# A change to a kernel

A Trainium2 kernel in raw Bass. Each change is traced through the code before it is run; then its result is given, and at the end why.

## The inputs

From the reference program:

~~~python
D_MODEL = 1024
BATCH = 1
SEQ = 512
DEPTH = 2
GRID_W = 64
CTX_LEN = 256
EPS = 1e-6
A_HEADS = 4
A_QK_DIM = 64
A_V_DIM = 2 * A_QK_DIM
B_HEADS = 8
B_HEAD_DIM = 64
A_Q_W = A_HEADS * 2 * A_QK_DIM
A_V_W = A_HEADS * A_V_DIM
B_W = B_HEADS * B_HEAD_DIM
ATTN_SPLITS = [A_Q_W, 2 * A_Q_W, 2 * A_Q_W + A_V_W, 2 * A_Q_W + A_V_W + B_W, 2 * A_Q_W + A_V_W + 2 * B_W]
ATTN_IN_W = 2 * A_Q_W + A_V_W + 3 * B_W
ATTN_OUT_W = A_V_W + B_W
Q_BLOCK = 128
NA_ROWS = 8
NA_COLS = 16
ROPE_BASE = 10000.0
CHUNK = 128
C_GROUPS = 8
C_WIDTH = D_MODEL
C_GROUP_W = C_WIDTH // C_GROUPS
PEER_HEADS = 8
N_KEYS = 128
N_EXPERTS = N_KEYS * N_KEYS
PEER_KEY_DIM = 256
PEER_HALF = PEER_KEY_DIM // 2
PEER_TOPK = 16
PEER_BLOCK = 128
N_ATTN_LAYERS = (DEPTH + 1) // 2
N_CHUNK_LAYERS = DEPTH // 2
kernel_name = "hybrid_diffattn_natten_chunkgmlp_peer_prefix"
_drawn_inputs = setup_inputs
def setup_inputs(seed: int = 0) -> dict:
    key = jax.random.key(seed)
    ks = jax.random.split(key, 26)
    D = D_MODEL
    La, Lc = N_ATTN_LAYERS, N_CHUNK_LAYERS
    def nrm(k, shape, s):
        return jax.random.normal(k, shape, jnp.float32) * s
    return {
        "x": nrm(ks[0], (BATCH, SEQ, D), 1.0),
        "c": nrm(ks[1], (BATCH, D), 1.0),
        "ctx": nrm(ks[2], (BATCH, CTX_LEN, D), 1.0),
        "c_ctx": nrm(ks[3], (D,), 1.0),
        "w_mod": nrm(ks[4], (DEPTH, D, 6 * D), D ** -0.5),
        "b_mod": nrm(ks[5], (DEPTH, 6 * D), 0.02),
        "attn_w_in": nrm(ks[6], (La, D, ATTN_IN_W), D ** -0.5),
        "attn_w_out": nrm(ks[7], (La, ATTN_OUT_W, D), ATTN_OUT_W ** -0.5),
        "lambda_q1": nrm(ks[8], (La, A_QK_DIM), 0.1),
        "lambda_k1": nrm(ks[9], (La, A_QK_DIM), 0.1),
        "lambda_q2": nrm(ks[10], (La, A_QK_DIM), 0.1),
        "lambda_k2": nrm(ks[11], (La, A_QK_DIM), 0.1),
        "subln_g": 1.0 + nrm(ks[12], (La, A_V_DIM), 0.05),
        "na_rpb": nrm(ks[13], (La, B_HEADS, 2 * NA_ROWS - 1, 2 * NA_COLS - 1), 0.5),
        "chunk_w_in": nrm(ks[14], (Lc, D, 2 * C_WIDTH), D ** -0.5),
        "chunk_b_in": nrm(ks[15], (Lc, 2 * C_WIDTH), 0.02),
        "chunk_ln_g": 1.0 + nrm(ks[16], (Lc, C_WIDTH), 0.05),
        "chunk_ln_b": nrm(ks[17], (Lc, C_WIDTH), 0.02),
        "chunk_w_s": nrm(ks[18], (Lc, C_GROUPS, CHUNK, CHUNK), CHUNK ** -0.5),
        "chunk_b_s": 1.0 + nrm(ks[19], (Lc, C_GROUPS, CHUNK), 0.05),
        "chunk_w_out": nrm(ks[20], (Lc, C_WIDTH, D), C_WIDTH ** -0.5),
        "peer_w_query": nrm(ks[21], (DEPTH, D, PEER_HEADS * PEER_KEY_DIM), D ** -0.5),
        "peer_sub_keys": nrm(ks[22], (DEPTH, PEER_HEADS, 2, N_KEYS, PEER_HALF), PEER_HALF ** -0.5),
        "peer_u": nrm(ks[23], (DEPTH, N_EXPERTS, D), D ** -0.5),
        "peer_v": nrm(ks[24], (DEPTH, N_EXPERTS, D), PEER_HEADS ** -0.5),
        "final_norm_g": 1.0 + nrm(ks[25], (D,), 0.05),
    }
def setup_inputs(seed=0):
    import zlib
    import numpy as np
    out = dict(_drawn_inputs(seed))
    spreads = {}
    factors = {'lambda_k1': 5.891, 'lambda_q2': 6.397, 'chunk_b_in': 3.39, 'chunk_ln_b': 4.607}
    for name, (base, spread) in spreads.items():
        noise = np.random.default_rng([zlib.crc32(name.encode()), seed]).standard_normal(out[name].shape)
        drawn = base * np.exp(spread * noise) if base else spread * noise
        out[name] = jnp.asarray(drawn.astype(out[name].dtype))
    for name, factor in factors.items():
        out[name] = (out[name] * factor).astype(out[name].dtype)
    return out
~~~

## The kernel

This version passes the check below. Parts that the changes do not touch are left out, as marked.

~~~python
import math
from contextlib import ExitStack
import numpy as np
import concourse.bass as bass
from concourse import mybir
F32 = mybir.dt.float32
F32R = mybir.dt.float32r
BF16 = mybir.dt.bfloat16
F16 = mybir.dt.float16
U32 = mybir.dt.uint32
ACT = mybir.ActivationFunctionType
ALU = mybir.AluOpType
AX = mybir.AxisListType.X
P = 128
D = 1024
KT = D // P
T = 512
TT = T // P
TC = 256
TK = T + TC
KK = TK // P
CW = 512
NMOD = 6 * D // CW
GRID_W = 64
NA_ROWS, NA_COLS = 8, 16
HA, HB, DH = 4, 8, 64
QK_SCALE = DH ** -0.5
LAM_INIT = 0.8 - 0.6 * math.exp(-0.3 * 0)
EPS = 1e-6
PH, NKEY, TOPK = 8, 128, 16
HP = 2 * PH
NE = NKEY * NKEY
DEPTH = 2
NEG = -3.0e38
MASKED = -1.0e30
RING = 3
PARTS = 4
# ... lines 38 to 61 left out
GSCALE = float(2 ** 15)
LEAD = 112
GATE_AT = (106, 108, 110)
NPK = PH * TOPK
# ... lines 66 to 71 stand in the diff
def at_least(eng, sem, value):
    if isinstance(value, int) and value <= 0:
        return
    eng.wait_ge(sem, value)
class Chain:
    def __init__(self, eng, sem, start=0):
        self.eng, self.sem, self.n = eng, sem, start
# ... lines 79 to 82 left out
def backbone(nc, a, out):
    with ExitStack() as ctx:
        def sb(name, kib, shape, dt=F32):
            return nc.alloc_sbuf_tensor_at(name, shape, dt, offset=BASE + int(kib * 1024))
        def sem(name):
            return ctx.enter_context(nc.semaphore(name))
        hT = sb("hT", 0, [P, KT, T])
        mods = sb("mods", 16, [P, DEPTH, 6 * KT, 2])
        ones = sb("ones", 16.75, [P, P])
        ident = sb("ident", 17.25, [P, P])
# ... lines 93 to 96 left out
        fing = sb("fing", 19, [P, KT])
# ... lines 98 to 100 left out
        bu = sb("bu", 22, [P, KT])
# ... lines 102 to 107 left out
        ones_row = sb("ones_row", 19.25, [1, P])
# ... lines 109 to 126 left out
        kbT = sb("kbT", 84, [P, HB // 2, TK])
        va = sb("va", 96, [P, KK, CW])
        vb = sb("vb", 108, [P, KK, CW])
        cosT = sb("cosT", 120, [P, T])
        sinT = sb("sinT", 122, [P, T])
        xinhi = sb("xinhi", 166, [P, KT, T], F32R)
        xinlo = sb("xinlo", 24, [P, KT, T], F32R)
        xchi = sb("xchi", 48, [P, KT, TC], F32R)
# ... lines 135 to 150 stand in the diff
        zs = sb("zs", 200.5, [P, 64])
        rz = sb("rz", 200.75, [P, 64])
# ... lines 153 to 224 left out
        Gin = [sb(f"Gin{n}", at, [P, TD]) for n, at in enumerate((186, 204, 96, 97.5))]
# ... lines 226 to 228 left out
        G_dram = [nc.dram_tensor(f"G_scratch{layer}", (NT, P, PD), F32, kind="Internal").ap()
                  for layer in range(DEPTH)]
        GH_dram = [nc.dram_tensor(f"GH_scratch{layer}", (NT, P, P), F32, kind="Internal").ap()
                  for layer in range(DEPTH)]
# ... lines 233 to 242 stand in the diff
        chunks = ([("attn_in", 0, c) for c in range(NIN)] + [("attn_out", 0, c) for c in range(NOUT)]
                  + [("query", 0, c) for c in range(NQ)] + [("gate_in", 0, c) for c in range(NGI)]
                  + [("gate_out", 0, c) for c in range(NOUT)] + [("query", 1, c) for c in range(NQ)])
        W_IN = 0
# ... lines 247 to 253 left out
        slot_of, landed_by, before = [], [], []
        taken = [[] for _ in range(RING + 1)]
        for n, (kind, layer, c) in enumerate(chunks):
# ... lines 257 to 263 left out
        in_evict = []
        IN_BANKS = 6
# ... lines 266 to 269 left out
        def in_job(c, use, bank, operands, shared=None):
# ... lines 271 to 275 left out
        def columns(c, f, x, xl):
            lo = ring_lo[slot_of[W_IN + c]]
# ... lines 278 to 282 left out
        def tokens(c, x, xl, tt):
            lo = ring_lo[slot_of[W_IN + c]]
# ... lines 285 to 289 left out
        for c, (name, dst) in enumerate((("rope", qaT), ("rope", kaT), ("v", va), ("copy", qbT), ("copy", kbT),
                                         ("v", vb))):
            if name == "v":
                for tt in range(KK):
                    x, xl, at = (xinhi, xinlo, tt) if tt < TT else (xchi, xclo, tt - TT)
# ... lines 295 to 312 left out
        ropes = [e[3] for e in in_evict if e[0] == "rope"]
# ... lines 314 to 320 left out
        tab_in = sem("tab_in")
        modall_in = [sem(f"modall_in{c}") for c in range(2 * D // CW)]
# ... lines 323 to 354 left out
        x_scaled = sem("x_scaled")
        x_ready = sem("x_ready")
        proj_mm = sem("proj_mm")
        proj_out = sem("proj_out")
# ... lines 359 to 361 left out
        bias_in = [sem(f"bias_in{n}") for n in range(2)]
        score_mm = sem("score_mm")
# ... lines 364 to 367 left out
        probsT_ready = sem("probsT_ready")
        av_mm = sem("av_mm")
# ... lines 370 to 378 left out
        score_done = sem("score_done")
        S_ready = sem("S_ready")
# ... lines 381 to 387 stand in the diff
        G_zeroed = sem("G_zeroed")
        G_put = [sem(f"G_put{r}") for r in range(TT)]
# ... lines 390 to 447 left out
        units = []
# ... lines 449 to 451 left out
        for h in range(HB // 2):
            for qt in range(TT):
                units.append(("near", h, qt))
        NU = len(units)
        HEAD_END = HA * TT
        K_ORDER = [HA, 0, 1, HA + 1, 2, 3, HA + 2, HA + 3]
        SPLIT_AT = {22: 2, 24: 1, 26: 2, 28: 1, 30: 1}
        MEAN_AT, ROOT_AT, INV_AT = HEAD_END + 1, HEAD_END + 2, HEAD_END + 3
        NORM_AT = {20: 0, 22: 1, 24: 2, 26: 3}
# ... lines 461 to 467 stand in the diff
        NORMS = [(hT, T, xm, 0, sh1, sc1, 0), (ctxT, TC, xc, 0, sh1, sc1, 1), (hT, T, xm, 0, sh2, sc2, 0),
                 (hT, T, xm, 1, sh1, sc1, 0), (hT, T, xm, 1, sh2, sc2, 0), (hT, T, xm, None, None, None, 0)]
        SUMMED = (0, 2, 4, 6)
        POOL_PAIRS = {2: 0, 3: 2, 4: 0, 5: 2}
        def paired(n, j):
            if j < POOL_PAIRS[n]:
                return sq_paired, sum(POOL_PAIRS[w] for w in range(2, n)) + j + 1
# ... lines 475 to 477 left out
        RINV = [rinv, rinvc, rinv, rinv, rinv, rinv]
        NORM_BANK = [6, 6, 0, 2, 0, 2]
        SPLIT_AS = {0: (xinhi, xinlo), 1: (xchi, xclo), 2: (xhi, xlo), 3: (ghi, glo), 4: (xhi, xlo)}
# ... lines 481 to 499 left out
        R_BANK = 6
# ... lines 501 to 515 left out
        def chunk_used(n):
            kind, layer, c = chunks[n]
# ... lines 518 to 528 left out
        def _(sp):
# ... lines 530 to 532 left out
            sp.dma_start(ident[:, :], a["ident"]).then_inc(consts_in, 16)
            def load_chunk(n):
                if before[n] is not None:
                    sp.wait_ge(*chunk_used(before[n]))
                kind, layer, c = chunks[n]
# ... lines 538 to 545 left out
            sp.dma_start(hT[:, :, :], a["xT"].rearrange("(k p) t -> p k t", p=P)).then_inc(h_in, 16)
# ... lines 547 to 551 left out
            def load_mod_part(m):
                if mbefore[m] is not None:
                    sp.wait_ge(mod_read, mbefore[m] - NP1 + 1)
                layer, c, part = m // (PARTS * NMOD), m // PARTS % NMOD, m % PARTS
                rows = KT // PARTS
                sp.dma_start(modw[mslot[m]][:, :, :],
                             a["w_mod"][layer].rearrange("(k p) n -> p k n", p=P)[
                                 :, part * rows:(part + 1) * rows, c * CW:(c + 1) * CW]
                             ).then_inc(mod_in[mslot[m]], 16)
            for m in range(NP1, SOON):
                load_mod_part(m)
# ... lines 563 to 569 stand in the diff
            for _, what, n in sorted(events):
                (load_chunk if what else load_mod_part)(n)
            for n in range(W_OUT, W_OUT + NOUT):
                load_chunk(n)
            def zero_gates(layer, n):
                sp.dma_start(G_dram[layer][n * ZROWS:(n + 1) * ZROWS].rearrange("m p t -> p m t"),
                             zeros[:, :].unsqueeze(1).to_broadcast([P, ZROWS, PD])).then_inc(G_zeroed, 16)
            for h in range(HB // 2):
# ... lines 578 to 586 stand in the diff
                        zero_gates(0, n)
            sp.wait_ge(mix_used, 1)
# ... lines 589 to 684 left out
            for k in range(KT):
                sp.wait_ge(x_scaled, 5 * KT + k + 1)
# ... lines 687 to 689 left out
        def _(act_e):
# ... lines 691 to 705 left out
            def stats(n, while_added=None, while_summed=None):
# ... lines 707 to 709 left out
                for k in range(KT):
# ... lines 711 to 716 left out
                    nc.scalar.activation(squares(n, k), src[:, k, :], ACT.Square).then_inc(sq_ready, 1)
# ... lines 718 to 724 left out
            def shift(n):
                src, width, dst, layer, sh, sc, who = NORMS[n]
                for k in range(KT):
                    act_e.wait_ge(x_scaled, n * KT + k + 1)
                    to = SPLIT_AS[n][0] if n in SPLIT_AS else dst
                    nc.scalar.activation(to[:, k, :], dst[:, k, :], ACT.Identity,
                                         bias=mods[:, layer, sh + k, who:who + 1]).then_inc(x_ready, 1)
            def split_mix(i0, i1):
                for i in range(i0, i1):
# ... lines 734 to 738 left out
                    nc.scalar.copy(mixhi_of(i)[:, :], slots[n][:, mix_row(i), :]).then_inc(mix_hi, 1)
            def row_to_sbuf(n):
                act_e.wait_ge(row_mm, n + 1)
                nc.scalar.copy(modrow[:, n, :], ps[0:2, n, :]).then_inc(row_out, 1)
# ... lines 743 to 752 left out
            def split_in(i):
# ... lines 754 to 758 left out
                nc.scalar.copy(inhi[i % 4][:, :], slots[n][:, i % KT, :]).then_inc(in_hi, 1)
# ... lines 760 to 764 left out
            for i in range(NIN * KT):
                if i % KT == KT - 1:
                    for kind, c, done, dst, bank in in_evict:
                        if c == i // KT:
                            act_e.wait_ge(proj_mm, done)
                            nc.scalar.copy(dst, bank).then_inc(rope_raw if kind == "rope" else proj_out, 1)
# ... lines 771 to 775 left out
            nc.scalar.activation(lamv[:, 2:4], lamv[:, 0:2], ACT.Exp).then_inc(lam_exp, 1)
            def exps(u, m):
                j = 2 * u + m
# ... lines 779 to 792 stand in the diff
                f = h if kind == "diff" else HA + h
                nc.scalar.copy(oT[:, f, qt * P:(qt + 1) * P], o_bank).then_inc(o_out, 1)
                if kind == "diff":
                    at_least(act_e, osum_mm, u - 1)
                    nc.scalar.activation(osq[:, u % 2, :], o_bank, ACT.Square).then_inc(osq_ready, 1)
            done_rows = 0
            def split_rows(n):
                for k in K_ORDER[n:n + 1]:
                    if k < HA:
                        act_e.wait_ge(o_normed, k + 1)
                    else:
                        act_e.wait_ge(o_out, HEAD_END + (k - HA + 1) * TT)
                    nc.scalar.copy(ohi[:, k, :], oT[:, k, :]).then_inc(o_hi, 1)
# ... lines 806 to 821 stand in the diff
                    act_e.wait_ge(oms_ready, 1)
                    nc.scalar.activation(oms[:, 1, :], oms[:, 0, :], ACT.Sqrt).then_inc(orms_ready, 1)
# ... lines 824 to 826 left out
                if u == NU - 3:
                    act_e.wait_ge(av_mm, HEAD_END)
# ... lines 829 to 831 left out
            def split_query(layer, n):
# ... lines 833 to 840 left out
                nc.scalar.copy(qhi_of(layer, n)[:, :, :], ring[slot][:, :, cols]).then_inc(U_hi, 1)
# ... lines 842 to 844 left out
            def peer_route(layer):
# ... lines 846 to 850 left out
                def split_U(m):
                    slot, cols = pair_of(m)
                    act_e.wait_ge(U_in[slot], 16 * sum(w % 3 == slot for w in range(m // 2 + 1))
# ... lines 854 to 858 left out
                    nc.scalar.copy(Uhi[(HP + m) % 3][:, :, :], Uraw[slot][:, :, cols]).then_inc(U_hi, 1)
                queries(layer, NQ1, 6)
                for n in range(HP):
# ... lines 862 to 864 left out
                    nc.scalar.copy(qT[n % 2][:, :], query_bank(n)).then_inc(q_out, 1)
# ... lines 866 to 877 left out
                def gates_out(b):
# ... lines 879 to 881 left out
                    for i in range(2):
# ... lines 883 to 885 left out
                        nc.scalar.activation(G_st[c % 2][:, :, t0:t0 + 4].rearrange("p i t -> p t i"),
                                             hot_bank(half).rearrange("p (t i) -> p t i", t=4), ACT.Copy,
                                             scale=1.0 / GSCALE).then_inc(G_out, 1)
# ... lines 889 to 891 left out
                for m in range(NT):
# ... lines 893 to 897 left out
                    if m in EXP_AT:
                        r = ROUTE[EXP_AT[m]]
                        act_e.wait_ge(gate_logits, layer * TT + EXP_AT[m] + 1)
                        nc.scalar.activation(pick[r][:, 3, :, :], pick[r][:, 3, :, :], ACT.Exp).then_inc(gate_exp, 1)
# ... lines 902 to 908 left out
            def split_V(layer, m):
# ... lines 910 to 912 left out
                nc.scalar.copy(Vhi[m % 3][:, :], Vraw[m % NVRAW][:, :]).then_inc(V_hi, 1)
# ... lines 914 to 923 left out
            def u_out(c):
                for f in range(4 * c, 4 * c + 4):
                    act_e.wait_ge(u_mm, f + 1)
                    nc.scalar.activation(uT[:, f, :], ps[:, f, :], ACT.Gelu_apprx_tanh,
                                         bias=bu[:, f:f + 1]).then_inc(u_gelu, 1)
# ... lines 929 to 947 left out
            for k in range(KT):
                act_e.wait_ge(y_ready, k + 1)
                nc.scalar.copy(yhi[:, k, :], yT[:, k, :]).then_inc(y_hi, 1)
# ... lines 951 to 956 left out
        def _(pe):
# ... lines 958 to 988 left out
            def square_sums(n, j):
                k = SUMMED[j]
                pe.wait_ge(*paired(n, j))
                sums = ps[:, NORM_BANK[n], 0:TT]
# ... lines 993 to 1014 left out
            def rotate(rope):
                pe.wait_ge(rope_raw, rope + 1)
# ... lines 1017 to 1019 left out
            for i in range(NIN * KT):
# ... lines 1021 to 1026 left out
                for job_c, use, bank, operands, shared in in_jobs:
                    if job_c != c:
                        continue
                    if k == 0 and shared != 1 and use >= IN_BANKS:
                        kind, count = bank_user[use - IN_BANKS]
                        pe.wait_ge(rope_raw if kind == "rope" else proj_out, count)
                    if k == 0 and shared == 0:
                        nc.tensor.matmul(ps[:, use % IN_BANKS, :], zero_row[:, :],
                                         zero_row[:, 0:1].to_broadcast([1, T]), start=True, stop=False)
                    for n, (w, x) in enumerate(operands(k)):
                        mm = nc.tensor.matmul(bank, w, x, start=(shared is None and k == 0 and n == 0),
                                              stop=(shared != 0 and k == KT - 1 and n == 2))
                    if k == KT - 1:
                        mm.then_inc(proj_mm, 1)
                if k < KT - 1:
# ... lines 1042 to 1048 stand in the diff
                        modulation(n)
            pe.wait_ge(proj_out, sum(e[0] == "copy" for e in in_evict))
            pe.wait_ge(rope_out, 2 * HA)
            def scores(u):
# ... lines 1053 to 1058 stand in the diff
                        pe.wait_ge(bank_shared, u + 1)
                    mm = nc.tensor.matmul(scores_of(u)[:, m, c0:c1], q[lo:lo + DH, h, qt * P:(qt + 1) * P],
                                          kx[lo:lo + DH, h, c0:c1], start=True, stop=True)
                    if (m, c0) == (1, 0):
                        mm.then_inc(bank_shared, 1)
                mm.then_inc(score_mm, 1)
# ... lines 1065 to 1074 stand in the diff
                pe.wait_ge(probsT_ready, turned_before(u + 1))
                at_least(pe, o_out, u)
                if u == MEAN_AT - 1:
# ... lines 1078 to 1092 stand in the diff
                nc.tensor.matmul(osums[:, u:u + 1], osq[:, u % 2, :], ones[:, 0:1], start=True, stop=True
                                 ).then_inc(osum_mm, 1)
            def spread_roots(u):
                pe.wait_ge(o_out, u - 1)
                pe.wait_ge(spread_ready, NORM_AT[u] + 1)
                nc.tensor.matmul(ps[:, 7, :], ones[:, :], rspread[:, :], start=True, stop=True).then_inc(spread_mm, 1)
# ... lines 1099 to 1116 stand in the diff
            def mix_products(g, ready, count, tile, sem, bias=None, after=None, rounded=None):
                for k in range(KT):
                    pe.wait_ge(mix_split, g * KT + k + 1)
                    if rounded is not None and k < KT - 1:
# ... lines 1121 to 1152 left out
            def tokens_still(hi, lo):
                def tile(g, k, j):
                    rows = slice(j * P, j * P + P)
# ... lines 1156 to 1163 left out
            def peer_route(layer):
# ... lines 1165 to 1172 left out
                def query(n, k, terms=(0, 2, 1)):
                    slot, cols = query_tile(layer, n)
                    hi, lo = qhi_of(layer, n)[:, k, :], ring_lo[slot][:, k, cols]
# ... lines 1176 to 1299 left out
        def _(pool):
# ... lines 1301 to 1323 left out
            def put_gates(layer):
                pool.wait_ge(G_zeroed, 16 * NZERO * (layer + 1))
                for order, h in PUTS:
# ... lines 1327 to 1331 left out
                    for k in range(TOPK):
                        nc.gpsimd.indirect_dma_start(
                            G_dram[layer].rearrange("m p (t o) -> (m p t) o", o=1),
                            bass.IndirectOffsetOnAxis(ap=gidx[r][:, h * TOPK + k:h * TOPK + k + 1], axis=0),
                            pick[r][:, 3, h, k:k + 1], None, compute_op=ALU.add).then_inc(G_put[r], 16)
            def peer_rows(layer):
# ... lines 1338 to 1354 left out
                for p in range(NPK):
                    gather_V(p)
                    if p + TOPK < NPK:
# ... lines 1358 to 1363 stand in the diff
            peer_rows(0)
            mix_rest(2 * KT, 6 * KT + 4)
# ... lines 1366 to 1374 left out
        def _(dve):
            step = Chain(dve, dve_step)
            def modulation(layer, n0, n1, who):
# ... lines 1378 to 1381 left out
                sums = bank[:, col + 2 * n0:col + 2 * n1].rearrange("p (n w) -> p n w", w=2)[:, :, 0:who]
# ... lines 1383 to 1398 left out
            def stats(n):
                width, inv = NORMS[n][1], RINV[n]
# ... lines 1401 to 1413 left out
                nc.vector.reciprocal(inv[:, 0:width], inv[:, 0:width]).then_inc(rinv_ready, 1)
# ... lines 1415 to 1421 left out
            def rest_of_x(n, k, done=xin_split):
                _, _, dst, layer, sh, _, who = NORMS[n]
                hi, lo = SPLIT_AS[n]
# ... lines 1425 to 1429 left out
            def scaled(n):
                src, width, dst, layer, sh, sc, who = NORMS[n]
                if n >= 2:
                    dve.wait_ge(rspread_mm, n - 1)
                    inv = ps[:, R_BANK, :]
                else:
                    dve.wait_ge(rinv_ready, n + 1)
                    inv = RINV[n][:, 0:width]
# ... lines 1438 to 1445 stand in the diff
                    rest_of_x(n, KT - 1, x_split)
            def sum_part(m):
                i, part = m // PARTS, m % PARTS
                if part == 0:
                    at_least(dve, mod_mm, i - 1)
                dve.wait_ge(mod_in[mslot[m]], mlanded[m])
                rows = KT // PARTS
# ... lines 1453 to 1480 left out
            dve.sem_inc(mod_ready, 1)
            for k in range(KT):
                rest_of_x(0, k)
# ... lines 1484 to 1490 stand in the diff
            nc.vector.tensor_scalar(subg8[:, :], sublg[:, :], (1.0 - LAM_INIT) * D, None, ALU.mult
                                    ).then_inc(lam_sum, 1)
            for i in range(NIN * KT):
# ... lines 1494 to 1500 left out
                        sum_part(m)
# ... lines 1502 to 1509 stand in the diff
            dve.wait_ge(rope_out, 2 * HA)
# ... lines 1511 to 1524 stand in the diff
                dve.wait_ge(score_mm, u + 1)
# ... lines 1526 to 1543 stand in the diff
                kind, h, qt = units[u]
                j = 2 * u
                dve.wait_ge(exp_done, j + 2)
                if kind == "diff":
                    step(nc.vector.reciprocal(rz[:, j + 1:j + 2], zs[:, j + 1:j + 2]))
                    step(nc.vector.scalar_tensor_tensor(out=nlr[:, u:u + 1], in0=rz[:, j + 1:j + 2],
                                                        scalar=zs[:, j:j + 1], in1=lamv[:, 5:6],
                                                        op0=ALU.mult, op1=ALU.mult))
                else:
                    step(nc.vector.reciprocal(rz[:, j:j + 2], zs[:, j:j + 2]))
                at_least(dve, probsT_mm, turned_before(u - 1))
                if kind == "diff":
                    to = Abuf[u % 2][:, 0:TK]
                    last = nc.vector.scalar_tensor_tensor(out=to, in0=Ebuf[:, (j + 1) % 4, :], scalar=nlr[:, u:u + 1],
# ... lines 1558 to 1564 stand in the diff
                dve.wait_ge(osum_mm, HEAD_END)
                z0 = zs[:, 0:2 * HEAD_END:2]
                step(nc.vector.scalar_tensor_tensor(out=oms[:, 1, :], in0=z0, scalar=EPS, in1=z0,
                                                    op0=ALU.mult, op1=ALU.mult))
                nc.vector.scalar_tensor_tensor(out=oms[:, 0, :], in0=osums, scalar=float(D // P), in1=oms[:, 1, :],
                                               op0=ALU.mult, op1=ALU.add).then_inc(oms_ready, 1)
# ... lines 1571 to 1575 left out
            def normed(h):
                dve.wait_ge(spread_mm, h + 1)
                nc.vector.scalar_tensor_tensor(out=oT[:, h, :], in0=oT[:, h, :], scalar=subg8[:, :],
                                               in1=ps[:, 7, :], op0=ALU.mult, op1=ALU.mult).then_inc(o_normed, 1)
# ... lines 1580 to 1587 left out
            for u in range(NU):
# ... lines 1589 to 1602 left out
                if u + 2 < NU:
                    maxima(u + 2)
                    ahead = u + 2 + TT - HEAD_END
                    if 0 <= ahead < TT * (HB // 2):
                        masked_bias(ahead // TT, ahead % TT)
            rest_of_rows(KT - 1)
# ... lines 1609 to 1616 stand in the diff
                            join(2 * layer + 2, j)
# ... lines 1618 to 1620 left out
            def peer_route(layer):
# ... lines 1622 to 1626 left out
                def picks(order):
# ... lines 1628 to 1633 left out
                    def top16(rows, vals, ids, src, points):
                        for i in rows:
                            last = nc.vector.max(vals(i)[:, 0:8], src(i))
# ... lines 1637 to 1639 left out
                        for i in rows:
                            last = nc.vector.max_index(ids(i)[:, 0:8], vals(i)[:, 0:8], src(i))
# ... lines 1642 to 1644 left out
                        for i in rows:
                            last = nc.vector.match_replace(src(i), vals(i)[:, 0:8], src(i), NEG)
# ... lines 1647 to 1649 left out
                        for i in rows:
                            last = nc.vector.max(vals(i)[:, 8:16], src(i))
# ... lines 1652 to 1654 left out
                        for i in rows:
                            last = nc.vector.max_index(ids(i)[:, 8:16], vals(i)[:, 8:16], src(i))
# ... lines 1657 to 1662 left out
                    for a0, a1, nb in ((0, FULL, TOPK), (FULL, TOPK, SHORT)):
                        shape = [P, PH, a1 - a0, nb]
                        c0 = 0 if a0 == 0 else FULL * TOPK
                        last = nc.vector.tensor_tensor(
# ... lines 1667 to 1717 left out
                    nc.vector.tensor_scalar(aidx[:, :].rearrange("p (h k) -> p h k", h=PH), key1[:, :, :],
                                            float(T), row_no[:, 0:1], ALU.mult, ALU.add).then_inc(idx_ready, 1)
# ... lines 1720 to 1727 left out
                def turned():
                    dve.wait_ge(pickT_mm, layer + 1)
                    nc.vector.tensor_copy(pickT[:, :, :].rearrange("p n t -> p (n t)"), ps[:, 7, :]
                                          ).then_inc(pickT_out, 1)
# ... lines 1732 to 1897 left out
    mask = np.where((key >= first) & (key < first + NA_COLS), 0.0, MASKED).astype(f)
# ... lines 1899 to 1947 left out
~~~

## The check

Each version is built for the chip and then run in the instruction-level simulator with its race detector on. The run must end, and the outputs must be finite and agree with the reference within bounds. A version can fail by a data race, a semaphore race, a deadlock, NaN or inf, wrong values, a read of memory that it has not written, or a refusal by the build. The simulator fills memory that was never written with NaN and refuses most reads of bytes that still belong to an earlier tile.

## Change 1, to the kernel above

~~~diff
--- before.py
+++ after.py
@@ -66,6 +66,16 @@
 SUM_AT = 8
 NVROW = 4
 NVRAW = 5
+BAND = 16
+BANDS = ((0, 24), (8, 40), (24, 56), (40, 64))
+NEAR_W = [(c1 - c0) * NA_ROWS for c0, c1 in BANDS]
+TABLES = (0, 1, 1, 2)
+TABLE_BANDS = (0, 1, 3)
+TABLE_AT = [sum(NEAR_W[j] for j in TABLE_BANDS[:n]) for n in range(len(TABLE_BANDS) + 1)]
+MASK_AT = [at // NA_ROWS for at in TABLE_AT]
+TABLE_PARTS = (((0, 0, 24, 0), (1, 8, 32, 0)), ((1, 0, 8, 24), (2, 8, 24, 0), (2, 0, 8, 16)))
+NEAR_KEYS = (((0, 192),), ((128, 320), (64, 128)), ((256, 448), (192, 256)), ((384, 512), (320, 384)))
+SIDE_AT = (P, P, P, DH)
 FULL, SHORT = 4, 4
 NCAND = FULL * TOPK + (TOPK - FULL) * SHORT
 BASE = 17408
@@ -135,16 +145,18 @@
         xclo = sb("xclo", 40, [P, KT, TC], F32R)
         inhi = [sb(f"inhi{n}", at, [P, CW], F32R) for n, at in enumerate((124, 126, 202, 204))]
         rot = sb("rot", 132, [P, P])
-        mask = sb("mask", 132.5, [P, GRID_W])
+        mask = sb("mask", 132.5, [P, MASK_AT[-1]])
         ropetmp = sb("ropetmp", 198, [P, T])
         oT = sb("oT", 24, [P, KT, T])
-        btab = [sb(f"btab{n}", at, [P, 2, 16, GRID_W]) for n, at in enumerate((40, 174))]
+        btab = [sb(f"btab{n}", at, [P, 2, TABLE_AT[-1]]) for n, at in enumerate((40, 174))]
+        vmix = [sb(f"vmix{n}", at, [P, CW]) for n, at in enumerate((202, 204))]
+        braw = [sb(f"braw{n}", at, [P, 2, TABLE_AT[-1]]) for n, at in enumerate((45, 168.5))]
         osq = sb("osq", 54, [P, 2, P])
         rspread = sb("rspread", 166, [P, T])
         oms = sb("oms", 168, [P, 2, HA * TT])
         Ebuf = sb("Ebuf", 182, [P, 4, TK])
-        ATbuf = [sb(f"ATbuf{n}", at, [P, 2 * TK]) for n, at in enumerate((120, 48))]
-        Abuf = [sb(f"Abuf{n}", at, [P, 2 * TK]) for n, at in enumerate((126, 194))]
+        ATbuf = [sb(f"ATbuf{n}", at, [P, 2 * T]) for n, at in enumerate((120, 50))]
+        Abuf = [sb(f"Abuf{n}", at, [P, 2 * T]) for n, at in enumerate((126, 194))]
         mxc = sb("mxc", 201.25, [P, 2, 2])
         mx = sb("mx", 200, [P, 64])
         nmx = sb("nmx", 200.25, [P, 64])
@@ -233,10 +245,18 @@
         act_dram = [nc.dram_tensor(f"act_scratch{layer}", (NT, P, T), F32, kind="Internal").ap()
                     for layer in range(DEPTH)]
         ps = ctx.enter_context(nc.psum_tensor("ps", [P, 8, T], F32))
+        def near_scores(u, c0, c1):
+            b = 3 * (u % 2)
+            return ps[:, b:b + 2, c0:c1]
+        def by_row(x):
+            return x.rearrange("p (r c) -> p c r", r=NA_ROWS)
+        def by_column(x):
+            return x.rearrange("p (c r) -> p c r", r=NA_ROWS)
         def scores_of(u):
             b = 3 * (u % 2)
             return ps[:, b:b + 3, :].rearrange("p b n -> p (b n)").rearrange("p (m k) -> p m k", m=2)
-        turned = ps[:, 6, :]
+        def turned(u, n):
+            return ps[:, 6 if n == 0 or units[u][0] == "diff" else 5, :]
         o_bank = ps[:, 7, 0:P]
         osums = ps[:, 7, P:P + HA * TT]
         NIN, NOUT, NQ, NGI = 6, 2, 4, 4
@@ -381,7 +401,7 @@
         gate_logits = sem("gate_logits")
         gate_exp = sem("gate_exp")
         pick_ready = sem("pick_ready")
-        bias_used = sem("bias_used")
+        bias_masked = sem("bias_masked")
         bank_shared = sem("bank_shared")
         H_step = sem("H_step")
         zeros_ready = sem("zeros_ready")
@@ -461,7 +481,14 @@
         def maps(u):
             return 1 if units[u][0] == "diff" else 2
         def pieces(u):
-            return ((0, 4), (4, KK)) if maps(u) == 1 else ((0, 4), (4, 8), (8, 2 * KK))
+            return ((0, 4), (4, KK)) if maps(u) == 1 else ((0, 4), (4, 8))
+        def keys_of(u):
+            return (NEAR_W[units[u][2]] if maps(u) == 2 else T) + TC
+        def blocks(u):
+            if maps(u) == 1:
+                return [b * P for b in range(KK)]
+            w, side = NEAR_W[units[u][2]], SIDE_AT[units[u][2]]
+            return [m * T + at for m in range(2) for at in (0, side, w, w + P)]
         def turned_before(u):
             return sum(len(pieces(w)) for w in range(max(u, 0)))
         sh1, sc1, g1, sh2, sc2, g2 = [KT * n for n in range(6)]
@@ -563,7 +590,7 @@
             load_chunk(W_IN + 1)
             for dst, name in ((cosT, "cosT"), (sinT, "sinT"), (rot, "rot"), (lamin, "lam"), (sublg, "subln_g"),
                               (iota, "iota"), (iota16, "iota16"), (iota8, "iota8"),
-                              (fing, "final_g"), (bu, "bu"), (mask, "mask"), (ones_row, "ones_row")):
+                              (fing, "final_g"), (bu, "bu"), (ones_row, "ones_row")):
                 sp.dma_start(dst[tuple(slice(None) for _ in dst.shape)], a[name]).then_inc(tab_in, 16)
             events = [(KT * (c - 1), 1, c) for c in range(2, NIN)]
             events += [(PART_AT[mbefore[m]], 0, m) for m in range(SOON, PARTS * NCH)]
@@ -578,9 +605,22 @@
                 if h < 2:
                     sp.wait_ge(proj_mm, len(in_jobs))
                 else:
-                    sp.wait_ge(bias_used, h - 1)
-                sp.dma_start(btab[h % 2][:, :, :, :], a["btab"][2 * h:2 * h + 2].rearrange("h p s k -> p h s k")
-                             ).then_inc(bias_in[h % 2], 16)
+                    sp.wait_ge(bias_masked, h - 1)
+                if h == 0:
+                    for n, j in enumerate(TABLE_BANDS):
+                        for r in range(NA_ROWS):
+                            sp.dma_start(mask[r:P:NA_ROWS, MASK_AT[n]:MASK_AT[n + 1]],
+                                         a["mask"][j * BAND:(j + 1) * BAND, BANDS[j][0]:BANDS[j][1]]
+                                         ).then_inc(bias_in[0], 16)
+                for r in range(NA_ROWS):
+                    for n, j in enumerate(TABLE_BANDS):
+                        c0, c1 = BANDS[j]
+                        for m in range(2):
+                            sp.dma_start(
+                                braw[h % 2][r:P:NA_ROWS, m, TABLE_AT[n]:TABLE_AT[n + 1]].rearrange(
+                                    "q (s k) -> q s k", s=NA_ROWS),
+                                a["btab"][2 * h + m, j * BAND:(j + 1) * BAND,
+                                          NA_ROWS - 1 - r:2 * NA_ROWS - 1 - r, c0:c1]).then_inc(bias_in[h % 2], 16)
                 if h == 1:
                     sp.wait_ge(zeros_ready, 1)
                     for n in range(NZERO):
@@ -779,14 +819,17 @@
                 if m == 0:
                     act_e.wait_ge(nmax_ready, u + 1)
                     at_least(act_e, probs_ready, u - 1)
-                nc.scalar.activation(Ebuf[:, j % 4, :], scores_of(u)[:, m, :], ACT.Exp, bias=nmx[:, j:j + 1],
+                n = keys_of(u)
+                raw = scores_of(u)[:, m, :] if maps(u) == 1 else near_scores(u, 0, n)[:, m, :]
+                nc.scalar.activation(Ebuf[:, j % 4, 0:n], raw, ACT.Exp, bias=nmx[:, j:j + 1],
                                      scale=QK_SCALE, accum_out=zs[:, j:j + 1]).then_inc(exp_done, 1)
             def probsT_out(u, n):
                 b0, b1 = pieces(u)[n]
                 act_e.wait_ge(probsT_mm, turned_before(u) + n + 1)
                 if n == 0:
                     at_least(act_e, av_mm, u - 1)
-                nc.scalar.copy(ATbuf[u % 2][:, b0 * P:b1 * P], turned[:, 0:(b1 - b0) * P]).then_inc(probsT_ready, 1)
+                nc.scalar.copy(ATbuf[u % 2][:, b0 * P:b1 * P], turned(u, n)[:, 0:(b1 - b0) * P]
+                               ).then_inc(probsT_ready, 1)
             def outputs(u):
                 kind, h, qt = units[u]
                 act_e.wait_ge(av_mm, u + 1)
@@ -806,16 +849,15 @@
             exps(0, 0)
             exps(0, 1)
             for u in range(NU + 1):
-                if u >= 1:
+                if u >= 1 and maps(u - 1) == 1:
                     probsT_out(u - 1, 1)
                 if u + 1 < NU:
                     exps(u + 1, 0)
-                if u >= 1 and maps(u - 1) == 2:
-                    probsT_out(u - 1, 2)
-                if u + 1 < NU:
                     exps(u + 1, 1)
                 if u < NU:
                     probsT_out(u, 0)
+                if u < NU and maps(u) == 2:
+                    probsT_out(u, 1)
                 if u >= 1:
                     outputs(u - 1)
                 if u == ROOT_AT:
@@ -1042,7 +1084,7 @@
                     mm.then_inc(in_used, 1)
                 if i in ROPE_AT:
                     if ROPE_AT[i] == 0:
-                        pe.wait_ge(tab_in, 16 * 12)
+                        pe.wait_ge(tab_in, 16 * 11)
                     rotate(ROPE_AT[i])
                 for n in range(NFIRST, NCH):
                     if MOD_AT[n] == i:
@@ -1053,6 +1095,20 @@
                 kind, h, qt = units[u]
                 at_least(pe, exp_done, 2 * (u - 1))
                 q, kx = (qaT, kaT) if kind == "diff" else (qbT, kbT)
+                if kind == "near":
+                    w = NEAR_W[qt]
+                    parts, c0 = [], 0
+                    for k0, k1 in NEAR_KEYS[qt] + ((T, TK),):
+                        parts.append((c0, c0 + k1 - k0, k0, k1))
+                        c0 += k1 - k0
+                    for c0, c1, k0, k1 in parts:
+                        for m in range(2):
+                            lo = DH * m
+                            mm = nc.tensor.matmul(near_scores(u, c0, c1)[:, m, :],
+                                                  q[lo:lo + DH, h, qt * P:(qt + 1) * P], kx[lo:lo + DH, h, k0:k1],
+                                                  start=True, stop=True)
+                    mm.then_inc(score_mm, 1)
+                    return
                 for m, c0, c1 in ((0, 0, T), (1, 0, TC), (1, TC, TK), (0, T, TK)):
                     lo = DH * m
                     if (m, c1) == (0, TK):
@@ -1065,10 +1121,10 @@
             def turn(u, n):
                 b0, b1 = pieces(u)[n]
                 pe.wait_ge(probs_ready, u + 1)
-                at_least(pe, probsT_ready, turned_before(u) + n)
-                for b in range(b0, b1):
-                    mm = nc.tensor.transpose(turned[:, (b - b0) * P:(b - b0 + 1) * P],
-                                             Abuf[u % 2][:, b * P:(b + 1) * P], ident[:, :])
+                at_least(pe, probsT_ready, turned_before(u) + n - (1 if u > HEAD_END else 0))
+                for b, at in enumerate(blocks(u)[b0:b1]):
+                    mm = nc.tensor.transpose(turned(u, n)[:, b * P:(b + 1) * P],
+                                             Abuf[u % 2][:, at:at + P], ident[:, :])
                 mm.then_inc(probsT_mm, 1)
             def av(u):
                 kind, h, qt = units[u]
@@ -1078,15 +1134,24 @@
                     pe.wait_ge(oms_ready, 1)
                 if u + 1 in NORM_AT:
                     pe.wait_ge(o_normed, NORM_AT[u + 1] + 1)
+                if kind == "near":
+                    pe.wait_ge(proj_out, sum(e[0] == "copy" for e in in_evict) + 4)
+                    for n in range(4):
+                        if n == 1:
+                            v, p0, p1 = ((vb[:, 1, :], 0, DH), (vmix[0], 0, P), (vmix[1], 0, P), (vb[:, 2, :], DH, P))[qt]
+                        else:
+                            v, p0, p1 = vb[:, {0: qt, 2: TT, 3: TT + 1}[n], :], 0, P
+                        for m in range(2):
+                            b = 4 * m + n
+                            mm = nc.tensor.matmul(o_bank[m * DH:(m + 1) * DH, :],
+                                                  v[p0:p1, (2 * h + m) * DH:(2 * h + m + 1) * DH],
+                                                  ATbuf[u % 2][p0:p1, b * P:(b + 1) * P],
+                                                  start=(n == 0), stop=(n == 3))
+                    mm.then_inc(av_mm, 1)
+                    return
                 for kt in range(KK):
-                    for m in range(maps(u)):
-                        if kind == "diff":
-                            to, v = o_bank, va[:, kt, h * P:(h + 1) * P]
-                        else:
-                            to, v = o_bank[m * DH:(m + 1) * DH, :], vb[:, kt, (2 * h + m) * DH:(2 * h + m + 1) * DH]
-                        b = m * KK + kt
-                        mm = nc.tensor.matmul(to, v, ATbuf[u % 2][:, b * P:(b + 1) * P],
-                                              start=(kt == 0), stop=(kt == KK - 1))
+                    mm = nc.tensor.matmul(o_bank, va[:, kt, h * P:(h + 1) * P], ATbuf[u % 2][:, kt * P:(kt + 1) * P],
+                                          start=(kt == 0), stop=(kt == KK - 1))
                 mm.then_inc(av_mm, 1)
             def square_sum(u):
                 pe.wait_ge(osq_ready, u + 1)
@@ -1099,18 +1164,18 @@
             scores(0)
             scores(1)
             for u in range(NU + 1):
-                if u >= 1:
+                if u >= 1 and maps(u - 1) == 1:
                     turn(u - 1, 1)
                 if u + 2 < NU:
                     scores(u + 2)
-                if u >= 1 and maps(u - 1) == 2:
-                    turn(u - 1, 2)
                 if 2 <= u and u - 2 < HEAD_END:
                     square_sum(u - 2)
                 if u in NORM_AT:
                     spread_roots(u)
                 if u < NU:
                     turn(u, 0)
+                if u < NU and maps(u) == 2:
+                    turn(u, 1)
                 if u >= 1:
                     av(u - 1)
             pe.wait_ge(o_out, NU)
@@ -1358,6 +1423,10 @@
                         gather_act(p + TOPK)
                 for k in SUMMED[0:2]:
                     pair(2 * layer + 3, k)
+            pool.wait_ge(proj_out, sum(e[0] == "copy" for e in in_evict))
+            for n in range(2):
+                nc.gpsimd.tensor_copy(vmix[n][0:DH, :], vb[0:DH, n + 2, :]).then_inc(proj_out, 1)
+                nc.gpsimd.tensor_copy(vmix[n][DH:P, :], vb[DH:P, n, :]).then_inc(proj_out, 1)
             mix_rest(0, 2 * KT)
             peer_rests(0)
             put_gates(0)
@@ -1438,8 +1507,11 @@
                 split = n >= 2 and n in SPLIT_AS
                 for k in range(KT):
                     scale = fing[:, k:k + 1] if sc is None else mods[:, layer, sc + k, who:who + 1]
-                    nc.vector.scalar_tensor_tensor(out=dst[:, k, :], in0=src[:, k, :], scalar=scale,
-                                                   in1=inv, op0=ALU.mult, op1=ALU.mult).then_inc(x_scaled, 1)
+                    to, rows, roots_of = dst[:, k, :], src[:, k, :], inv
+                    if n == 0:
+                        to, rows, roots_of = by_column(to), by_row(rows), by_row(inv)
+                    nc.vector.scalar_tensor_tensor(out=to, in0=rows, scalar=scale,
+                                                   in1=roots_of, op0=ALU.mult, op1=ALU.mult).then_inc(x_scaled, 1)
                     if split and k >= 1:
                         rest_of_x(n, k - 1, x_split)
                 if split:
@@ -1484,7 +1556,7 @@
                 if k % 2 == 1:
                     sum_part(NP1 + k // 2)
             scaled(1)
-            dve.wait_ge(tab_in, 16 * 12)
+            dve.wait_ge(tab_in, 16 * 11)
             step(nc.vector.tensor_tensor(lamtmp[:, :, :], lamin[:, 0:4:2, :], lamin[:, 1:4:2, :], ALU.mult))
             step(nc.vector.tensor_reduce(lamv[:, 0:2], lamtmp[:, :, :], AX, ALU.add))
             nc.vector.memset(zeros[:, :], 0.0).then_inc(zeros_ready, 1)
@@ -1502,8 +1574,10 @@
                 if i - 1 in ROPE_AT:
                     rope = ROPE_AT[i - 1]
                     dve.wait_ge(rope_mm, rope + 1)
-                    step(nc.vector.tensor_tensor(ropetmp[:, :], ps[:, IN_BANKS, :], sinT[:, :], ALU.mult))
-                    step(nc.vector.tensor_tensor(ropes[rope], ropes[rope], cosT[:, :], ALU.mult))
+                    step(nc.vector.tensor_tensor(by_column(ropetmp[:, :]), by_column(ps[:, IN_BANKS, :]),
+                                                 by_row(sinT[:, :]), ALU.mult))
+                    step(nc.vector.tensor_tensor(by_column(ropes[rope]), by_column(ropes[rope]), by_row(cosT[:, :]),
+                                                 ALU.mult))
                     nc.vector.tensor_tensor(ropes[rope], ropes[rope], ropetmp[:, :], ALU.add).then_inc(rope_out, 1)
             modulation(0, g1, 6 * KT, 1)
             modulation(1, 0, 6 * KT, 1)
@@ -1511,14 +1585,23 @@
             dve.wait_ge(lam_exp, 1)
             step(nc.vector.tensor_tensor(lamv[:, 4:5], lamv[:, 3:4], lamv[:, 2:3], ALU.subtract))
             step(nc.vector.tensor_scalar(lamv[:, 5:6], lamv[:, 4:5], -LAM_INIT, None, ALU.add))
-            step(nc.vector.tensor_scalar(mask[:, :], mask[:, :], 1.0 / QK_SCALE, None, ALU.mult))
             def masked_bias(h, part):
                 if part == 0:
-                    dve.wait_ge(bias_in[h % 2], 16 * (h // 2 + 1))
-                table = btab[h % 2][:, :, :, :].rearrange("p h s k -> p (h s) k")[:, 8 * part:8 * (part + 1), :]
-                step(nc.vector.scalar_tensor_tensor(out=table, in0=table, scalar=1.0 / QK_SCALE,
-                                                    in1=mask[:, :].unsqueeze(1).to_broadcast([P, 8, GRID_W]),
-                                                    op0=ALU.mult, op1=ALU.add))
+                    dve.wait_ge(bias_in[h % 2], 16 * NA_ROWS * len(TABLE_BANDS) * (2 * (h // 2 + 1) + 1 - h % 2))
+                if h == 0 and part == 0:
+                    step(nc.vector.tensor_scalar(mask[:, :], mask[:, :], 1.0 / QK_SCALE, None, ALU.mult))
+                for n, c0, c1, to in TABLE_PARTS[part % 2]:
+                    rows = slice(TABLE_AT[n], TABLE_AT[n + 1])
+                    last = nc.vector.scalar_tensor_tensor(
+                        out=by_column(btab[h % 2][:, part // 2, rows])[:, to:to + c1 - c0, :],
+                        in0=by_row(braw[h % 2][:, part // 2, rows])[:, c0:c1, :], scalar=1.0 / QK_SCALE,
+                        in1=mask[:, MASK_AT[n] + c0:MASK_AT[n] + c1].unsqueeze(2).to_broadcast([P, c1 - c0, NA_ROWS]),
+                        op0=ALU.mult, op1=ALU.add)
+                if part < TT - 1:
+                    step(last)
+                else:
+                    last.then_inc(bias_masked, 1)
+                    dve.wait_ge(bias_masked, h + 1)
             def maxima(u):
                 kind, h, qt = units[u]
                 j = 2 * u
@@ -1526,18 +1609,15 @@
                 if kind == "diff":
                     step(nc.vector.tensor_reduce(mx[:, j:j + 2], scores_of(u), AX, ALU.max))
                 else:
-                    step(nc.vector.tensor_reduce(mxc[:, u % 2, :], scores_of(u)[:, :, T:TK], AX, ALU.max))
-                    row = NA_ROWS - 1 - 2 * qt
+                    w, at = NEAR_W[qt], TABLE_AT[TABLES[qt]]
+                    step(nc.vector.tensor_reduce(mxc[:, u % 2, :], near_scores(u, w, w + TC), AX, ALU.max))
                     for m in range(2):
-                        near = scores_of(u)[:, m, 0:T]
+                        near = near_scores(u, 0, w)[:, m, :]
                         last = nc.vector.tensor_tensor_reduce(
-                            out=near, in0=near,
-                            in1=btab[h % 2][:, m, row:row + NA_ROWS, :].rearrange("p r c -> p (r c)"),
+                            out=near, in0=near, in1=btab[h % 2][:, m, at:at + w],
                             scale=1.0, scalar=mxc[:, u % 2, m:m + 1], op0=ALU.add, op1=ALU.max,
                             accum_out=mx[:, j + m:j + m + 1])
                     step(last)
-                    if qt == TT - 1:
-                        dve.sem_inc(bias_used, 1)
                 nc.vector.tensor_scalar(nmx[:, j:j + 2], mx[:, j:j + 2], -QK_SCALE, None,
                                         ALU.mult).then_inc(nmax_ready, 1)
             def probabilities(u):
@@ -1558,7 +1638,8 @@
                                                           in1=Ebuf[:, j % 4, :], op0=ALU.mult, op1=ALU.add)
                 else:
                     for m in range(2):
-                        last = nc.vector.tensor_scalar(Abuf[u % 2][:, m * TK:(m + 1) * TK], Ebuf[:, (j + m) % 4, :],
+                        n = keys_of(u)
+                        last = nc.vector.tensor_scalar(Abuf[u % 2][:, m * T:m * T + n], Ebuf[:, (j + m) % 4, 0:n],
                                                        rz[:, j + m:j + m + 1], None, ALU.mult)
                 last.then_inc(probs_ready, 1)
             def mean_squares():
@@ -1609,8 +1690,10 @@
             def add_projection(layer):
                 for f in range(KT):
                     dve.wait_ge(h_mm, layer * KT + f + 1)
-                    nc.vector.scalar_tensor_tensor(out=hT[:, f, :], in0=ps[:, f, :],
-                                                   scalar=mods[:, layer, g1 + f, 0:1], in1=hT[:, f, :],
+                    sums, rows = ps[:, f, :], hT[:, f, :]
+                    if layer == 0:
+                        sums, rows = by_column(sums), by_row(rows)
+                    nc.vector.scalar_tensor_tensor(out=rows, in0=sums, scalar=mods[:, layer, g1 + f, 0:1], in1=rows,
                                                    op0=ALU.mult, op1=ALU.add).then_inc(h_added, 1)
                     if f == 3:
                         for j in range(2):
~~~

### Trace

1. The hunks, in the diff's order.
- Constants: bands, widths and table offsets for near attention.
- SBUF: `mask` grows to 80 columns, `btab` becomes 5 KiB each at 40 and 174, `vmix` is new at 202 and 204, `braw` is new at 45 and 168.5, `ATbuf` and `Abuf` become 4 KiB.
- PSUM helpers: `near_scores` uses banks 0,1 or 3,4; `turned(u, n)` uses bank 6, or 5 for the second near piece.
- `bias_used` becomes `bias_masked`. `pieces`, `keys_of` and `blocks` are changed or added.
- SP: `mask` leaves `tab_in`; strided mask and `braw` loads count on `bias_in`.
- ACT: `exps`, `probsT_out` and the loop order.
- PE: `tab_in` count 11, near `scores`, `turn`, near `av`, loop order.
- Pool: four `vmix` copies, each adding one to `proj_out`.
- DVE: `scaled(0)` and the rope go to column-major order; `masked_bias`, `maxima` and `probabilities` change; `add_projection(0)` goes back to row order.

2. Sizes. `NEAR_W` = 192, 256, 256, 192. `TABLE_AT` = 0, 192, 448, 640 and `MASK_AT` = 0, 24, 56, 80. `btab` is 2·640·4 = 5120 bytes: 40–45 and 174–179. `braw` takes 45–50 and 168.5–173.5. `ATbuf` takes 120–124 and 50–54, next to `osq` at 54. `Abuf` takes 126–130 and 194–198. `oms` ends at 168.125, and `Ebuf` is 182–194. Among printed attention buffers nothing overlaps. `mask` ends at 132.8125 instead of 132.75. Allocations on lines 153 to 224 and others are left out, so tenants of 168.5–173.5, 202–206 and the 64 bytes after the old mask cannot be checked there.

3. Do the new tenants collide with projection buffers? `braw[0]` covers parts of `xclo` and `xchi`, `braw[1]` part of `xinhi`. SP holds `sp.wait_ge(proj_mm, len(in_jobs))` before h=0, and PE is the last printed reader. `vmix` covers `inhi[2]` and `inhi[3]`. Pool waits for all the copy evictions, whose last ones follow the products of chunk 5. The reads of `inhi` precede that.

4. Token order. `by_row(src)` yields (c, r) and `by_column(dst)` stores at c·8+r, with 8 rows and 64 columns. Rope takes `cosT` and `sinT` by row against data by column, and the final add has both sides at c·8+r. `add_projection(0)` reads PSUM by column and updates `hT` by row. The full attention is indifferent to key order. The two tensor inputs of the rope product are one PSUM and one SBUF operand, so the limit of one PSUM tensor input stated in the Trainium skill, "PSUM — Partial Sum Buffer", holds.

5. Which keys does each block use? The query columns of qt=1 are 16–31, with window starts within 8–24, so band 8–40 covers them. Its keys are 64–320. The score columns are keys 128–320 in 0–192, keys 64–128 in 192–256, context in 256–512. Block 0 is tile 1. Block 1 at 128 holds keys 256–320 on partitions 0–63 and 64–128 on partitions 64–127. `vmix[0]` holds exactly `vb[0:DH, 2]` and `vb[DH:P, 0]`. For qt=2 the same reasoning gives tiles 3 and 1, as `vmix[1]` holds.
For qt=0, block 1 at 128 has keys 128–192 on partitions 0–63, then context that `p1 = DH` leaves out. For qt=3 the side is 64, so keys 320–384 stand at columns 128–192, on partitions 64–127, against `vb[:, 2, :]` from DH. Context blocks start at w and w+128. All reads of `Abuf` end at 448 or 512 per map, which `probabilities` writes.

6. Does the bias match? The old slice began at `NA_ROWS - 1 - 2 * qt`, so for the first 64 rows of `btab` index s is key row − query row + 7. The new load takes s from 7−r to 15−r for query row r: the same relation. Partition r+8i receives query column 16j+i. Destination and source are both [16, 8, width].
Table 1 moves local columns 8–32 to 0 and 0–8 to 24, as the key order of qt=1 and qt=2 needs; interior windows are not clipped, so sharing is valid. Table 2 moves 8–24 to 0 and 0–8 to 16, the order 384–512 then 320–384. Parts 0,1 fill map 0 and parts 2,3 map 1.

7. `bias_in` counts. h=0: 24 mask loads and 48 bias loads, 72·16; the formula gives 16·24·3. h=1: 48·16, formula factor 2. h=2: 120, factor 5. h=3: 96, factor 4. Each wait asks for everything issued so far, so partial completions cannot fill it. SP loads h=2 only after `bias_masked` 1, which DVE gives on its last read of `braw[0]`. Part 0 starts at u=10 and part 3 ends at u=13, before `maxima(16)` at u=14. The table of h+1 is written while h is read, from the other `btab`. `dve.wait_ge(bias_masked, h + 1)` closes the read after write.

8. `tab_in`: the printed list without mask has 11 names, and both printed waits ask for 16·11. Mask is scaled after its own wait, in `h == 0 and part == 0`. Any further wait in omitted lines is unseen.

9. Banks. Near scores of map 0 and map 1, which come from row tiles 0 and 64, land in different banks, so dropping `bank_shared` for near opens no row-tile collision. Columns reach at most 512, one bank. Bank 5: the last diff scores there are unit 15. `turn(16, 1)` waits `probs_ready` 17, which follows `exp_done` 34, hence after ACT's and DVE's reads of unit 15. Odd scores from 17 on use 3 and 4, the even ones 0 and 1.

10. Is the relaxed wait in `turn` sound? `turned_before(16)` = 32. `turn(16,0)` waits 32 and `turn(16,1)` waits 33. `turn(17,0)` waits 33, the copy of (16,0) out of bank 6. `turn(17,1)` waits 34, the copy of (16,1) out of bank 5. `turn(23,0)` waits 45, the copy of (22,0). Each bank is empty before reuse. `ATbuf` is guarded by `av_mm`, `Abuf` by `probsT_mm` at `turned_before(u - 1)`.

11. Could the loops lock? Iteration 16: PE does `turn(15,1)`, `scores(18)` on `exp_done` 34, `square_sum(14)`, `turn(16,0)`, `turn(16,1)`, `av(15)`. ACT does `probsT_out(15,1)`, `exps(17)`, both copies of 16, `outputs(15)`. `exps(17)` needs scores issued at PE's iteration 15, and `exps(16)` ran at ACT's iteration 15. At u=32 only `av(31)` and `outputs(31)` remain. No cycle appears.

12. Near `av`: for qt=3, K=64 at row 64 is a legal start. Both maps use the same row tile at that step and write partitions 0–63 and 64–127 of bank 7, so no two different row tiles of one mode meet there. Each map's first product opens its own quadrants; the second is not cleared by the first. Completed `osums` data stay, as `first_mm` clears bits and not data.

13. `proj_out`: Pool waits for ACT's full count before adding its four, so smaller waits are met by ACT alone, and PE's N+4 needs all of them. Each copy stays within its own partitions. Pool has no PSUM operand. Nothing printed puts a wait on attention ahead of these copies.

14. Weighing. No printed fault is found. The riskiest access is PE's read of `vmix` for qt 1 and 2, closed by `pe.wait_ge(proj_out, ... + 4)`; next is reuse of bank 5, closed by the `turn` wait. What is left is hidden overlap in SBUF at 168.5 or 202, or an unseen wait on a changed semaphore. The forecast is a pass.

Verdict before the run: it passes the check (chance of passing: 79 in 100).

### Result

The version passed the check. It also gave the right result on a Trainium2 chip.

## Why change 1 passed

A near version failed with a data race:

~~~text
PsumBankConflict: PSUM bank conflict (core 0): PE WRITE(ps) and the earlier PE WRITE(ps) both use PSUM bank 7, partitions 0-31, and nothing orders them: the earlier instruction is PE instruction #1339 and engine PE is only synchronized with PE instructions through #1324. PSUM collision: two Tensor Engine matmuls from different row tiles (stationary operands at SBUF partitions 0 and 64, tiling mode 64x64) write the same PSUM bank quadrant (partitions 0-63 and 0-63) without ordering. The PE array runs different row tiles of one tiling mode concurrently; on trn2 this is NRT error 1004 (PSUM_COLLISION) at 4 or more fp32 columns per matmul and silently wrong sums at 1-2 columns.
[cut]
~~~

From that version to this one (the hunks that bear on the fault; 3 others are left out):

~~~diff
--- before.py
+++ after.py
@@ -76,8 +75,6 @@
 MASK_AT = [at // NA_ROWS for at in TABLE_AT]
 TABLE_PARTS = (((0, 0, 24, 0), (1, 8, 32, 0)), ((1, 0, 8, 24), (2, 8, 24, 0), (2, 0, 8, 16)))
-NEAR_KEYS = ([((0, 192),), ((0, 0, P), (128, 0, DH), None)],
-             [((128, 320), (64, 128)), ((0, 0, P), (128, 0, DH), (128, DH, P))],
-             [((256, 448), (192, 256)), ((0, 0, P), (128, 0, DH), (128, DH, P))],
-             [((384, 512), (320, 384)), ((0, 0, P), None, (64, DH, P))])
+NEAR_KEYS = (((0, 192),), ((128, 320), (64, 128)), ((256, 448), (192, 256)), ((384, 512), (320, 384)))
+SIDE_AT = (P, P, P, DH)
 FULL, SHORT = 4, 4
 NCAND = FULL * TOPK + (TOPK - FULL) * SHORT
@@ -153,4 +150,5 @@
         oT = sb("oT", 24, [P, KT, T])
         btab = [sb(f"btab{n}", at, [P, 2, TABLE_AT[-1]]) for n, at in enumerate((40, 174))]
+        vmix = [sb(f"vmix{n}", at, [P, CW]) for n, at in enumerate((202, 204))]
         braw = [sb(f"braw{n}", at, [P, 2, TABLE_AT[-1]]) for n, at in enumerate((45, 168.5))]
         osq = sb("osq", 54, [P, 2, P])
@@ -1139,17 +1136,14 @@
                     pe.wait_ge(o_normed, NORM_AT[u + 1] + 1)
                 if kind == "near":
-                    own, after, ahead = NEAR_KEYS[qt][1]
-                    tiles = [(0, qt, 0, P)]
-                    if after is not None:
-                        tiles.append((1, qt + 1) + after[1:])
-                    tiles.append((2, TT, 0, P))
-                    if ahead is not None:
-                        tiles.append((1, qt - 1) + ahead[1:])
-                    tiles.append((3, TT + 1, 0, P))
-                    for n, tile, p0, p1 in tiles:
+                    pe.wait_ge(proj_out, sum(e[0] == "copy" for e in in_evict) + 4)
+                    for n in range(4):
+                        if n == 1:
+                            v, p0, p1 = ((vb[:, 1, :], 0, DH), (vmix[0], 0, P), (vmix[1], 0, P), (vb[:, 2, :], DH, P))[qt]
+                        else:
+                            v, p0, p1 = vb[:, {0: qt, 2: TT, 3: TT + 1}[n], :], 0, P
                         for m in range(2):
                             b = 4 * m + n
                             mm = nc.tensor.matmul(o_bank[m * DH:(m + 1) * DH, :],
-                                                  vb[p0:p1, tile, (2 * h + m) * DH:(2 * h + m + 1) * DH],
+                                                  v[p0:p1, (2 * h + m) * DH:(2 * h + m + 1) * DH],
                                                   ATbuf[u % 2][p0:p1, b * P:(b + 1) * P],
                                                   start=(n == 0), stop=(n == 3))
@@ -1430,4 +1424,8 @@
                 for k in SUMMED[0:2]:
                     pair(2 * layer + 3, k)
+            pool.wait_ge(proj_out, sum(e[0] == "copy" for e in in_evict))
+            for n in range(2):
+                nc.gpsimd.tensor_copy(vmix[n][0:DH, :], vb[0:DH, n + 2, :]).then_inc(proj_out, 1)
+                nc.gpsimd.tensor_copy(vmix[n][DH:P, :], vb[DH:P, n, :]).then_inc(proj_out, 1)
             mix_rest(0, 2 * KT)
             peer_rests(0)
~~~

The likeliest place to break was near `av`, where a key block is made of two half tiles. For qt 1 and 2, keys on partitions 0-63 come from one tile of `vb` and keys on 64-127 from another.

The near version multiplied them separately: `tiles.append((1, qt + 1) + after[1:])` with K rows 0-63, then `tiles.append((1, qt - 1) + ahead[1:])` with rows 64-127, both into the same `o_bank` quadrants. The full-height TT product between them and the queue order were no ordering for the checker. The message names bank 7, stationary partitions 0 and 64 and mode 64x64. It does not name the unit; likely it is the first qt=1 unit, map 0.

Here Pool builds `vmix`, and `v, p0, p1` gives `(vmix[0], 0, P), (vmix[1], 0, P)` for qt 1 and 2, so one K=128 product replaces both halves. In near `av`, half-height products remain only for qt 0 (rows 0-63) and qt 3 (rows 64-127), one row tile per unit. Between a qt 3 unit and the next head's qt 0, `at_least(pe, o_out, u)` waits for ACT's eviction.

The deciding rule, that different row tiles of one tiling mode may not write one bank quadrant unordered, is in the message and in the Trainium skill, "PSUM — Partial Sum Buffer". The near version on a chip: not run.

The trace in hindsight. Step 12 with step 5 decides: step 5 shows one full-height block through `vmix`, step 12 raises row tiles in bank 7. Step 12 covers only qt=3, though; it leaves out qt=0 and the hand-over from qt=3 (rows 64-127) to the next qt=0 (rows 0-63), which `at_least(pe, o_out, u)` orders. Step 14 ranks `vmix` visibility first rather than the row-tile conflict that `vmix` removes.

Recounted and right: 72, 48, 120 and 96 loads, 11 names, waits 32, 33, 33, 34 and 45. Steps 2, 3 and 8 lean on left-out allocations, readers of `inhi` and waits, and step 6 on the unseen host layout of `btab`; the pass settles those doubts for this version.

To carry over. When a contraction is split into half-height products that accumulate in one PSUM bank quadrant, list the start partition of each stationary operand and look for a semaphore wait between different row tiles; neither queue order nor an intervening full-height matmul satisfied the checker here.
